# A change to a kernel

A Trainium2 kernel in raw Bass. Each change is traced through the code before it is run; then its result is given, and at the end why.

## The inputs

From the reference program:

~~~python
D_MODEL = 1024
BATCH = 1
SEQ = 1024
DEPTH = 1
DEC_BATCH = 1
DEC_SEQ = 64
PAST_LEN = 512
CHUNK = 64
QBLOCK = 128
EPS = 1e-6
MLA_HEADS = 8
Q_LORA = 256
KV_LORA = 128
NOPE_DIM = 64
ROPE_DIM = 32
V_DIM = 64
QK_DIM = NOPE_DIM + ROPE_DIM
ATT_WIDTH = MLA_HEADS * V_DIM
ROPE_BASE = 10000.0
GM_HEADS = 8
GM_HEAD_DIM = 64
GM_WIDTH = GM_HEADS * GM_HEAD_DIM
GM_CHUNK = 128
MIX_WIDTH = ATT_WIDTH + GM_WIDTH
IN_COLS = Q_LORA + KV_LORA + ROPE_DIM + 2 * GM_WIDTH
N_GROUPS = 4
EXPERTS_PER_GROUP = 8
N_EXPERTS = N_GROUPS * EXPERTS_PER_GROUP
TOP_K = 2
D_EXPERT = 256
MOE_BLOCK = 128
kernel_name = "hymba_mla_gmlp_hmoe_stream_step"
_drawn_inputs = setup_inputs
def setup_inputs(seed: int = 0) -> dict:
    key = jax.random.key(seed)
    ks = iter(jax.random.split(key, 40))
    def nrm(shape, scale):
        return jax.random.normal(next(ks), shape, jnp.float32) * scale
    def gain(shape):
        return 1.0 + nrm(shape, 0.02)
    L, D = DEPTH, D_MODEL
    return {
        "x_prompt": nrm((BATCH, SEQ, D), 1.0),
        "x_sample": nrm((DEC_BATCH, DEC_SEQ, D), 1.0),
        "cache_ckv": nrm((L, DEC_BATCH, PAST_LEN, KV_LORA), 1.0),
        "cache_krope": nrm((L, DEC_BATCH, PAST_LEN, ROPE_DIM), 1.0),
        "c_prompt": nrm((BATCH, D), 1.0),
        "c_sample": nrm((DEC_BATCH, D), 1.0),
        "w_ada": nrm((L, D, 6 * D), 0.3 * D ** -0.5),
        "b_ada": nrm((L, 6 * D), 0.01),
        "g_norm_mix": gain((L, D)),
        "w_in": nrm((L, D, IN_COLS), D ** -0.5),
        "g_q_lat": gain((L, Q_LORA)),
        "w_uq": nrm((L, Q_LORA, MLA_HEADS * QK_DIM), Q_LORA ** -0.5),
        "g_kv_lat": gain((L, KV_LORA)),
        "w_ukv": nrm((L, KV_LORA, MLA_HEADS * (NOPE_DIM + V_DIM)), KV_LORA ** -0.5),
        "g_qnorm": gain((L, QK_DIM)),
        "g_knorm": gain((L, QK_DIM)),
        "g_ln_v": gain((L, GM_WIDTH)),
        "b_ln_v": nrm((L, GM_WIDTH), 0.02),
        "w_spatial": nrm((L, GM_HEADS, GM_CHUNK, GM_CHUNK), GM_CHUNK ** -0.5),
        "b_spatial": gain((L, GM_HEADS, GM_CHUNK)),
        "g_out_attn": gain((L, ATT_WIDTH)),
        "g_out_gmlp": gain((L, GM_WIDTH)),
        "w_out": nrm((L, MIX_WIDTH, D), MIX_WIDTH ** -0.5),
        "g_norm_ffn": gain((L, D)),
        "w_router_group": nrm((L, D, N_GROUPS), D ** -0.5),
        "b_router_group": nrm((L, N_GROUPS), 0.01),
        "w_router_expert": nrm((L, D, N_EXPERTS), D ** -0.5),
        "b_router_expert": nrm((L, N_EXPERTS), 0.01),
        "w_gate_e": nrm((L, N_EXPERTS, D, D_EXPERT), D ** -0.5),
        "w_up_e": nrm((L, N_EXPERTS, D, D_EXPERT), D ** -0.5),
        "w_down_e": nrm((L, N_EXPERTS, D_EXPERT, D), D_EXPERT ** -0.5),
    }
def setup_inputs(seed=0):
    import zlib
    import numpy as np
    out = dict(_drawn_inputs(seed))
    spreads = {}
    factors = {'b_ada': 3.529,
     'g_q_lat': 8.0,
     'g_kv_lat': 7.297,
     'g_qnorm': 8.0,
     'g_knorm': 8.0,
     'g_ln_v': 2.8,
     'b_ln_v': 2.97,
     'b_spatial': 8.0,
     'g_out_attn': 8.0,
     'g_out_gmlp': 8.0,
     'g_norm_ffn': 8.0,
     'b_router_group': 8.0,
     'b_router_expert': 8.0}
    for name, (base, spread) in spreads.items():
        noise = np.random.default_rng([zlib.crc32(name.encode()), seed]).standard_normal(out[name].shape)
        drawn = base * np.exp(spread * noise) if base else spread * noise
        out[name] = __import__('jax').numpy.asarray(drawn.astype(out[name].dtype))
    for name, factor in factors.items():
        out[name] = (out[name] * factor).astype(out[name].dtype)
    return out
~~~

## The kernel

This version passes the check below. Parts that the changes do not touch are left out, as marked.

~~~python
from contextlib import ExitStack
import numpy as np
import concourse.bass as bass
from concourse import mybir
F32 = mybir.dt.float32
BF16 = mybir.dt.bfloat16
I32 = mybir.dt.int32
U32 = mybir.dt.uint32
ALU = mybir.AluOpType
ACT = mybir.ActivationFunctionType
AXX = mybir.AxisListType.X
P = 128
D = 1024
KD = D // P
NT = 8
# ... lines 16 to 24 left out
GW = 512
# ... lines 26 to 34 left out
ADA_COLS = 256
ADA_CHUNKS = 6 * D // ADA_COLS
# ... lines 37 to 43 left out
        self.sem, self.n = sem, 0
# ... lines 45 to 48 left out
    def __call__(self, ins, signal=None):
# ... lines 50 to 53 left out
class Banks:
# ... lines 55 to 64 left out
    def claim(self, pe, tag):
        b, _, before = self.at[tag]
# ... lines 67 to 71 left out
    def read(self, eng, tag):
        b, use, _ = self.at[tag]
# ... lines 74 to 93 left out
def build_in(nc, a, o, ctx):
    def sem(name):
        return nc.alloc_semaphore(name)
    cursor = [(nc.sbuf_base + 63) // 64 * 64]
    def sb(name, shape, dt=F32):
        n = int(np.prod(shape[1:])) * (2 if dt == BF16 else 4)
        t = nc.alloc_sbuf_tensor_at(name, list(shape), dt, offset=cursor[0])
        cursor[0] += (n + 31) // 32 * 32
        assert cursor[0] <= nc.sbuf_usable_end, (name, cursor[0])
        return t
# ... lines 104 to 112 left out
    gm_d = nc.dram_tensor("gmlp_scratch", (TOK, GW), F32).ap()
# ... lines 114 to 130 left out
    ones = sb("ones", [P, P])
# ... lines 132 to 135 left out
    W_in = sb("W_in", [P, KD, LAT + 2 * GW])
    W_out = sb("W_out", [P, KD, D])
    keep_out = cursor[0]
    W_uq = sb("W_uq", [P, 2, H * QK])
    W_ukv = sb("W_ukv", [P, H * (ND + VD)])
    c_in = sb("c_in", [P, 2, KD])
    c_act = sb("c_act", [P, KD, 2])
    A1 = sb("A1", [P, KD, 2])
    ada_w = sb("ada_w", [P, 3, KD, ADA_COLS])
    ada_row = sb("ada_row", [2, 2, ADA_COLS])
    xbuf = sb("xbuf", [P, 2, D])
    xn = sb("xn", [P, D])
    hT = sb("hT", [P, 2, KD, P])
    lat = sb("lat", [P, 2, LAT])
    latn = sb("latn", [P, QL + KVL])
    latT = sb("latT", [P, 3, P])
    u_sb = sb("u_sb", [P, 2, GW])
    gv = sb("gv", [P, GW])
    vrows = sb("vrows", [P, GW])
    qh = sb("qh", [P, H, QK])
    kh = sb("kh", [P, 2, H, QK])
# ... lines 157 to 163 stand in the diff
    sq_q = sb("sq_q", [P, H, QK])
    sq_k = sb("sq_k", [P, H, ND])
    rot = sb("rot", [P, H, RD])
    rot2 = sb("rot2", [P, H, RD])
    krot = sb("krot", [P, RD])
    ctmp = sb("ctmp", [P, RD])
    wsp = sb("wsp", [P, H, P])
    wspT = sb("wspT", [P, H, P])
    ln_g = sb("ln_g", [P, GW])
    ln_b = sb("ln_b", [P, GW])
    rope_q = sb("rope_q", [P, NT, 2 * RD])
    rope_k = sb("rope_k", [P, NT, 2 * RD])
    grope = sb("grope", [P, 2, 2 * RD])
    cck = sb("cck", [P, NC_, KVL + RD])
    st = sb("st", [P, 64])
    cursor[0] = keep_out
    kT = sb("kT", [QK, H, SEQ])
    vall = sb("vall", [P, NT, H * VD])
    qbuf = sb("qbuf", [P, 2, H, QK])
# ... lines 183 to 187 left out
    attn = sb("attn", [P, GW])
# ... lines 189 to 197 left out
    junk_v2 = sb("junk_v2", [P, GW])
# ... lines 199 to 249 left out
    s_ada = [sem(f"ada_chunk_loaded{i}") for i in range(3)]
    s_cache = sem("cache_loaded")
    s_wkv = sem("w_ukv_loaded")
    s_wlat = sem("w_in_lat_loaded")
    s_wgu = sem("w_in_gate_loaded")
    s_wgv = sem("w_in_value_loaded")
    s_wuq = sem("w_uq_loaded")
    s_wout = sem("w_out_loaded")
    s_x = [sem(f"x_loaded{i}") for i in range(2)]
    s_const = sem("pool_constants_ready")
    s_cact = sem("silu_c_ready")
    s_setup2 = sem("constants_ready")
    s_vec = sem("vectors_loaded")
    s_css = sem("cache_square_sums_ready")
    s_cn = sem("cache_normed")
    s_cT = sem("cache_transposed")
    s_fold1 = sem("gains_folded")
    s_wsp = sem("spatial_weights_ready")
    s_lss = sem("latent_square_sums_ready")
# ... lines 269 to 275 stand in the diff
    s_xn = sem("x_normed")
    s_hTa = sem("hT_by_act")
    s_hTv = sem("hT_by_dve")
    s_lat = sem("latents_copied")
    s_latn = sem("latents_normed")
    s_latT = sem("latents_transposed")
    s_proj = sem("projection_done")
    s_sqk = sem("k_squares_and_v_ready")
    s_u = sem("u_ready")
    s_gv = sem("gelu_v_ready")
    s_vr = sem("v_rows_ready")
    s_sqq = sem("q_squares_ready")
    s_kh = sem("k_ready")
    s_qh = sem("q_ready")
    s_gm = sem("gmlp_ready")
    s_out1 = {k: sem(f"stored_{k}") for k in ("lat0", "lat1", "k0", "k1", "v0", "v1", "q", "gm", "vs")}
    f1 = [sem(f"bank_filled{i}") for i in range(8)]
    e1 = [sem(f"bank_freed{i}") for i in range(8)]
    s_end1 = sem("projected")
    s_ms = sem("mean_squares_ready")
    s_rs = sem("reciprocal_roots_ready")
    act_step, dve_step, pool_step = (Signal(sem(f"{n}_step")) for n in ("act", "dve", "pool"))
# ... lines 298 to 303 stand in the diff
    key_order = [kt for t in range(NT + 1) for kt in kvs(t)] + [NT]
    kv_use = lambda kt: [(("kv0", kt), 3), (("kv1", kt), 3)]
    order1 = [(("ada", 0), 1), (("ada", 1), 1), ("vec", 1), (("adaT", 0), 1)]
    for j in range(2, SETUP_ADA):
        order1 += [(("ada", j), 1), (("adaT", j - 1), 1)]
    order1 += [(("adaT", SETUP_ADA - 1), 1), (("xT0", 0), 1), (("xT1", 0), 1), ("cT", 1), ("wsp0", 1), ("wsp1", 1)]
    for t in range(NT + 1):
# ... lines 311 to 326 stand in the diff
    b1 = Banks(psum, f1, e1, order1)
    s_ld2 = {k: [sem(f"{k}_reloaded{i}") for i in range(4 if k == "k" else 2)] for k in ("q", "k", "gm", "x")}
    s_vl = [sem(f"v_reloaded{i}") for i in range(2)]
    s_wr = sem("router_weights_loaded")
    s_qkT = sem("q_and_k_transposed")
    s_keys = sem("key_tile_consumed")
    s_S = [sem(f"scores_ready{i}") for i in range(2)]
    s_nmax = sem("row_max_ready")
    s_prob = sem("probabilities_ready")
    s_PT = sem("probabilities_transposed")
    s_O = sem("attention_accumulated")
    s_Ofree = sem("attention_copied")
    s_mrg = sem("merged_ready")
    s_mT = sem("merged_transposed")
    s_y = sem("out_projection_done")
    s_x2 = sem("residual_ready")
    s_x2sq = sem("residual_square_sum_ready")
    s_yfree = sem("out_projection_read")
    s_h2 = sem("ffn_input_ready")
# ... lines 346 to 367 left out
    def beside(s, h):
# ... lines 369 to 386 left out
    def uses(work, s, _):
# ... lines 388 to 396 left out
    for s, t in enumerate(seq):
        for h in range(H):
            order2 += [(("PT", t, h, j), 1) for j in range((len(blocks(t)) + 3) // 4)]
            for work in beside(s, h):
# ... lines 401 to 437 left out
    def bcast(ap, shape):
        return ap.broadcast_to(list(shape))
    def ada_rows(j):
        if j in END_ADA:
            c = (j - END_ADA[0]) * ADA_COLS
            return xn[0:2, c:c + ADA_COLS]
        return ada_row[0:2, j % 2, :]
    def store_tail(sp, s):
        t = seq[s]
        R = ROWS[t]
        sp.wait_ge(s_x2, s + 1)
        sp.dma_start(x2_d[P * t:P * t + R], x_att[:R, s % 2]).then_inc(s_st2[f"x2_{s % 2}"], 16)
        sp.wait_ge(s_h2, s + 1)
        sp.dma_start(h2_d[P * t:P * t + R], h2[:R]).then_inc(s_st2["h2"], 16)
    @block.sync
    def _(sp):
        sp.dma_start(c_in[:, 0, :], w["c_prompt"][0].rearrange("(p k) -> p k", k=KD)).then_inc(s_c, 16)
        sp.dma_start(c_in[:, 1, :], w["c_sample"][0].rearrange("(p k) -> p k", k=KD)).then_inc(s_c, 16)
# ... lines 456 to 462 stand in the diff
        win = w_in.rearrange("(k p) n -> p k n", p=P)
        ada(0)
        sp.dma_start(cck[:, :, 0:KVL], w["cache_ckv"][0, 0].rearrange("(c p) n -> p c n", p=P)).then_inc(s_cache, 16)
        sp.dma_start(cck[:, :, KVL:KVL + RD], w["cache_krope"][0, 0].rearrange("(c p) n -> p c n", p=P)).then_inc(s_cache, 16)
        ada(1)
        sp.dma_start(W_ukv[:], w["w_ukv"][0]).then_inc(s_wkv, 16)
        ada(2)
        x_load(0)
        for j in range(3, SETUP_ADA):
            ada(j)
        x_load(1)
        sp.dma_start(W_in[:, :, 0:LAT], win[:, :, 0:LAT]).then_inc(s_wlat, 16)
        sp.dma_start(W_in[:, :, LAT:LAT + GW], win[:, :, LAT:LAT + GW]).then_inc(s_wgu, 16)
        sp.dma_start(W_uq[:], w["w_uq"][0].rearrange("(k p) n -> p k n", p=P)).then_inc(s_wuq, 16)
        sp.dma_start(W_in[:, :, LAT + GW:], win[:, :, LAT + GW:]).then_inc(s_wgv, 16)
        def store_kv(kt):
            R = P if kt != SAMPLE else DEC
            order = key_order.index(kt) + 1
# ... lines 481 to 485 left out
        def store_gm(t):
# ... lines 487 to 491 left out
            sp.dma_start(gm_d[P * t:P * t + R], gm[:R]).then_inc(s_out1["gm"], 16)
        for t in range(NT + 1):
# ... lines 494 to 500 left out
            if t < NT:
                for j in loop_ada(t):
                    ada(j)
                if t == 0:
                    sp.wait_ge(s_const, 3)
# ... lines 506 to 514 left out
            if t == NT:
                for j in END_ADA[:3]:
                    ada(j)
            sp.wait_ge(s_qh, t + 1)
            sp.dma_start(q_d[P * t:P * t + R], qh[:R].rearrange("p h n -> p (h n)")).then_inc(s_out1["q"], 16)
        for j in END_ADA[3:]:
            ada(j)
        store_kv(NT)
        store_gm(NT)
        for k, m in (("lat0", 2 * (NT // 2 + 1)), ("lat1", 2 * (NT // 2)), ("k0", (NT + 2 + NC_) // 2), ("k1", (NT + 1 + NC_) // 2), ("v0", (NT + 2 + NC_) // 2), ("v1", (NT + 1 + NC_) // 2), ("q", NT + 1), ("gm", NT + 1), ("vs", 1)):
            sp.wait_ge(s_out1[k], 16 * m)
        sp.wait_ge(s_zst, 16 * NT)
        sp.sem_inc(s_end1, 1)
# ... lines 528 to 551 left out
        for s, t in enumerate(seq):
# ... lines 553 to 557 left out
            sp.dma_start(merged[:R, s % 2, GW:], gm_d[P * t:P * t + R]).then_inc(s_ld2["gm"][s % 2], 16)
# ... lines 559 to 567 left out
        sp.sem_inc(s_end2, 1)
# ... lines 569 to 614 left out
        sp.sem_inc(s_end4, 1)
# ... lines 616 to 620 left out
    def _(g):
        do = Serial(g, pool_step)
        do(g.memset(vecs[:], 0.0))
        g.sem_inc(s_const, 1)
        do(g.memset(ident[:], 0.0))
        do(g.affine_select(out=ident[:], in_=ident[:], compare_op=ALU.not_equal, fill=1.0, base=0, pattern=[[-1, P]], channel_multiplier=1))
        g.sem_inc(s_const, 1)
# ... lines 628 to 631 left out
        do(g.affine_select(out=tri[:], in_=tri[:], compare_op=ALU.is_gt, fill=0.0, base=0, pattern=[[1, P]], channel_multiplier=-1))
        do(g.memset(ones[:], 1.0))
        do(g.memset(mhalf[:], -0.5))
        do(g.memset(zeros[:], 0.0))
        g.sem_inc(s_const, 1)
        n_roots = 0
        def rstd(dst, src):
            nonlocal n_roots
            n_roots += 1
            g.wait_ge(s_ms, n_roots)
            do(g.tensor_scalar(dst, src, EPS, None, ALU.add))
            g.tensor_tensor(dst, dst, mhalf[:dst.shape[0], 0:dst.shape[1]], ALU.pow).then_inc(s_rs, 1)
        rstd(st[:, 16:20], st[:, 8:12])
        rstd(st[:, 2:3], st[:, 0:1])
        for t in range(NT + 1):
            R = ROWS[t]
            rstd(st[:R, 14:16], st[:R, 12:14])
            if t < NT:
                r = ROWS[t + 1]
                n = (t + 1) % 2
                rstd(st[:r, 2 + n:3 + n], st[:r, n:n + 1])
            for _ in kvs(t):
                rstd(st[:P, 32:40], st[:P, 32:40])
            if t:
                rstd(st[:P, 41:42], st[:P, 41:42])
            rstd(st[:R, 50:51], st[:R, 49:50])
            rstd(st[:R, 52:60], st[:R, 52:60])
        rstd(st[:DEC, 32:40], st[:DEC, 32:40])
        rstd(st[:DEC, 41:42], st[:DEC, 41:42])
        g.sem_inc(s_end1, 1)
# ... lines 662 to 665 left out
        g.sem_inc(s_setup2, 1)
        for s, t in enumerate(seq):
            if s:
                r = ROWS[seq[s - 1]]
                rstd(st2[:r, 42:43], st2[:r, 42:43])
            if s >= 2:
                r = ROWS[seq[s - 2]]
                rstd(st2[:r, 41:42], st2[:r, 40:41])
        rstd(st2[:, 42:43], st2[:, 42:43])
        for s in (LAST - 1, LAST):
            rstd(st2[:ROWS[seq[s]], 41:42], st2[:ROWS[seq[s]], 40:41])
        g.wait_ge(s_tab, 1)
        def gather(b, par, start):
# ... lines 679 to 682 left out
            g.sem_inc(s_idx, 1)
# ... lines 684 to 690 left out
        do.off = 0
# ... lines 692 to 694 left out
        def overflow(j):
# ... lines 696 to 699 left out
            g.sem_inc(s_idx, 1)
            g.indirect_dma_start(xg[:, 0], None, h2_d, bass.IndirectOffsetOnAxis(gi[:, 0:1].bitcast(U32), 0)).then_inc(s_xg[0], 16)
        overflow_blocks(g, n_ov, overflow)
        g.wait_ge(s_end4, 1)
        for t in range(NT + 1):
            R = ROWS[t]
            if t >= YBUF:
                g.wait_ge(s_yo, t - YBUF + 1)
            for k, dst in enumerate((y1b, y2b)):
                g.indirect_dma_start(dst[:R, t % YBUF], None, yb_d, bass.IndirectOffsetOnAxis(pos_i2[:R, k, t:t + 1].bitcast(U32), 0)).then_inc(s_g1[t % YBUF], 16)
    @block.tensor
    def _(pe):
        mm = nc.tensor.matmul
        tr = lambda out, in_, r: nc.tensor.transpose(out, in_, ident[:r, :r])
        def ada(j):
            pe.wait_ge(s_ada[j % 3], 16 * (j // 3 + 1))
            if j == 0:
                pe.wait_ge(s_cact, 1)
            ps = b1.claim(pe, ("ada", j))
            for k in range(KD):
# ... lines 720 to 730 stand in the diff
            R = P if kt != SAMPLE else DEC
            lhs = latT_c[:, kt - 9, :] if kt >= 9 else latT[:, 2, :R]
            for half in range(2):
                ps = b1.claim(pe, (f"kv{half}", kt))
                ins = mm(ps[:R, :], lhs, W_ukv[:, half * 512:(half + 1) * 512], start=True, stop=True)
                b1.full(ins, (f"kv{half}", kt))
        def xT_(t):
            R = ROWS[t]
            pe.wait_ge(s_xn, t + 1)
            for half in range(2):
                ps = b1.claim(pe, (f"xT{half}", t))
                for j in range(4):
                    k = 4 * half + j
                    ins = tr(ps[:, j * P:j * P + R], xn[:R, k * P:(k + 1) * P], R)
                b1.full(ins, (f"xT{half}", t))
        def proj(t, name, c0, n):
            R = ROWS[t]
            ps = b1.claim(pe, (name, t))
            for k in range(KD):
                ins = mm(ps[:R, 0:n], hT[:, t % 2, k, :R], W_in[:, k, c0:c0 + n], start=(k == 0), stop=(k == KD - 1))
            b1.full(ins, (name, t))
        def mix(t):
# ... lines 753 to 756 left out
            ps = b1.claim(pe, ("mix", t))
            for h in range(H):
                ins = mm(ps[:R, h * 64:(h + 1) * 64], wspT[:R, h, :R], vrows[:R, h * 64:(h + 1) * 64], start=True, stop=True)
            b1.full(ins, ("mix", t))
        for j in range(SETUP_ADA):
            ada(j)
            if j == 1:
                pe.wait_ge(s_const, 2)
# ... lines 765 to 767 left out
            if j:
                adaT([j - 1])
        adaT([SETUP_ADA - 1])
        xT_(0)
        pe.wait_ge(s_cn, 1)
        ps = b1.claim(pe, "cT")
        for c in range(NC_):
            ins = tr(ps[:, c * P:(c + 1) * P], cn[:, c, :], P)
        b1.full(ins, "cT")
        pe.wait_ge(s_params, 16 * 3)
        for half in range(2):
            ps = b1.claim(pe, f"wsp{half}")
            for j in range(4):
                ins = tr(ps[:, j * P:(j + 1) * P], wsp[:, 4 * half + j, :], P)
            b1.full(ins, f"wsp{half}")
        for t in range(NT + 1):
            R = ROWS[t]
            pe.wait_ge(s_hTa, t + 1)
            pe.wait_ge(s_hTv, t + 1)
            if t == 0:
                pe.wait_ge(s_wlat, 16)
            proj(t, "lat", 0, LAT)
            if t == 0:
                pe.wait_ge(s_cT, 1)
# ... lines 792 to 799 stand in the diff
            pe.wait_ge(s_latn, t + 1)
            ps = b1.claim(pe, ("latT", t))
            for j in range(3):
                ins = tr(ps[:, j * P:j * P + R], latn[:R, j * P:(j + 1) * P], R)
            b1.full(ins, ("latT", t))
            if t < NT:
# ... lines 806 to 816 stand in the diff
                pe.wait_ge(s_fold1, 2)
            for half in range(2):
                ps = b1.claim(pe, (f"q{half}", t))
                n = H * QK // 2
                for k in range(2):
                    ins = mm(ps[:R, 0:n], latT[:, k, :R], W_uq[:, k, half * n:(half + 1) * n], start=(k == 0), stop=(k == 1))
                b1.full(ins, (f"q{half}", t))
        for j in END_ADA[:2]:
            ada(j)
        kv(NT)
        mix(NT)
        for j in END_ADA[2:]:
            ada(j)
        adaT(END_ADA)
        pe.wait_ge(s_end1, 4)
        pe.wait_ge(s_fold, 1)
        pe.wait_ge(s_setup2, 1)
        nk, nv = 0, [0, 0]
        def S(s, h):
# ... lines 836 to 844 left out
            for c0 in range(0, n, 512):
# ... lines 846 to 849 left out
                ins = mm(out[:R, 0:m], qT[:, s % 2, h, :R], kT[:, h, k0 + c0:k0 + c0 + m], start=True, stop=not masked)
                if masked:
                    ins = mm(out[:R, m - DEC:m], mask_l[0:1, :R], mask_r[0:1, :], start=False, stop=True)
# ... lines 853 to 863 left out
        def O(s, h):
# ... lines 865 to 873 left out
            for b, r in bl:
                ins = mm(psum[7][:R, h * VD:(h + 1) * VD], probT[:r, u % 2, b, :R], vall[:r, slot0(t) + b, h * VD:(h + 1) * VD],
# ... lines 876 to 887 left out
        def out_(s, part):
# ... lines 889 to 894 left out
            for k in range(first, end):
                ins = mm(psum[6][:R, :], mT[:, k, :R], W_out[:, k, half * 512:(half + 1) * 512], start=(k == 0), stop=(k == KD - 1))
# ... lines 897 to 907 left out
        def router(s):
# ... lines 909 to 914 left out
            for k in range(KD):
                ins = mm(ps[:R, 0:NG + NE], h2T[:, k, :R], w_r[:, k, :], start=(k == 0), stop=(k == KD - 1))
# ... lines 917 to 950 left out
        for s in range(len(seq)):
            for h in range(H):
# ... lines 953 to 955 left out
                for name, of, part in beside(s, h):
# ... lines 957 to 973 left out
        mm(psum[0][:, 0:(NT + 1) * NE], tri[:], flat, start=True, stop=True)
        mm(psum[1][:, 0:(NT + 1) * NE], ones[:], flat, start=True, stop=True).then_inc(s_rank, 1)
        for k in range(2):
            pe.wait_ge(s_hot, k + 1)
            for t in range(NT + 1):
                R = ROWS[t]
                ins = mm(psum[2][:, 0:2 * NB], onehot[:R, k, t, :], bhot[:R, k, t].rearrange("p a b -> p (a b)"),
# ... lines 981 to 991 left out
        def gu(b, slot, nth):
# ... lines 993 to 995 left out
            for k in range(KD):
                mm(psum[2][:, 0:DE], xT[:, k, :], WG[:, slot, k, :], start=(k == 0), stop=(k == KD - 1))
            for k in range(KD):
                ins = mm(psum[3][:, 0:DE], xT[:, k, :], WU[:, slot, k, :], start=(k == 0), stop=(k == KD - 1))
# ... lines 1000 to 1005 left out
        def down(b, slot):
# ... lines 1007 to 1010 left out
            for half in range(2):
                for k in range(2):
                    ins = mm(psum[5 + half][:], hidT[:, k, :], WD[:, slot, k, half * 512:(half + 1) * 512], start=(k == 0), stop=(k == 1))
# ... lines 1014 to 1039 left out
        R = ROWS[seq[s]]
# ... lines 1041 to 1043 left out
    def _(act):
        do = Serial(act, act_step)
# ... lines 1046 to 1051 left out
        act.wait_ge(s_const, 1)
# ... lines 1053 to 1057 left out
        do(A(c_act[:].rearrange("p k v -> p v k"), c_in[:], ACT.Silu), Signal(s_cact))
# ... lines 1059 to 1063 left out
        act.dma_start(ln_g[:], bcast(w["g_ln_v"], [P, GW])).then_inc(s_params, 16)
        act.dma_start(ln_b[:], bcast(w["b_ln_v"], [P, GW])).then_inc(s_params, 16)
        def done(ins, sem):
            ins.then_inc(sem, 1)
        def kv(kt):
# ... lines 1069 to 1081 left out
            act.sem_inc(s_sqk, 1)
        def x_squares(t):
            R = ROWS[t]
            act.wait_ge(s_x[t % 2], 16 * (t // 2 + 1))
            do(A(junk[:R], xbuf[:R, t % 2], ACT.Square, scale=D ** -0.5, accum_out=st[:R, t % 2:t % 2 + 1]), sig[id(s_ss)])
        def hT_half(t):
            R = ROWS[t]
            v = prompt_or_sample(t)
            if t == 0:
                act.wait_ge(s_A1, 1)
            ps = b1.read(act, ("xT1", t))
            for j in range(4):
                k = 4 + j
                ins = A(hT[:, t % 2, k, :R], ps[:, j * P:j * P + R], ACT.Identity, bias=modT[:, k, v:v + 1], scale=A1[:, k, v:v + 1])
                if j < 3:
                    do(ins)
                else:
                    ins.then_inc(b1.free(("xT1", t)), 1)
            act.wait_ge(b1.free(("xT1", t)), b1.at[("xT1", t)][2] + 1)
            act.sem_inc(s_hTa, 1)
        def ada(j):
            ps = b1.read(act, ("ada", j))
            if j >= 2 and j not in END_ADA:
                act.wait_ge(s_modT, j - 1)
# ... lines 1106 to 1112 stand in the diff
                act.wait_ge(s_cache, 32)
                for c in range(NC_):
                    do(A(junk[:, 0:KVL], cck[:, c, 0:KVL], ACT.Square, scale=KVL ** -0.5, accum_out=st[:, 8 + c:9 + c]))
                act.sem_inc(s_css, 1)
            if j == 3:
                x_squares(0)
        hT_half(0)
        for t in range(NT + 1):
            R = ROWS[t]
            ps = b1.read(act, ("lat", t))
            if t >= 2:
                act.wait_ge(s_out1[f"lat{t % 2}"], 32 * (t // 2))
                act.wait_ge(s_kh, key_order.index(t - 2) + 1)
            done(A(lat[:R, t % 2], ps[:R, 0:LAT], ACT.Copy), b1.free(("lat", t)))
            act.wait_ge(b1.free(("lat", t)), b1.at[("lat", t)][2] + 1)
            act.sem_inc(s_lat, 1)
            if t:
                act.wait_ge(s_latn, t)
            do(A(junk[:R, 0:QL], lat[:R, t % 2, 0:QL], ACT.Square, scale=QL ** -0.5, accum_out=st[:R, 12:13]))
            do(A(junk[:R, 0:KVL], lat[:R, t % 2, QL:QL + KVL], ACT.Square, scale=KVL ** -0.5, accum_out=st[:R, 13:14]))
            act.sem_inc(s_lss, 1)
            if t < NT:
                x_squares(t + 1)
            for kt in kvs(t):
                kv(kt)
            ps = b1.read(act, ("u", t))
            if t >= 2:
                act.wait_ge(s_gm, t - 1)
            done(A(u_sb[:R, t % 2], ps[:R, :], ACT.Gelu_apprx_tanh), b1.free(("u", t)))
            act.wait_ge(b1.free(("u", t)), b1.at[("u", t)][2] + 1)
            act.sem_inc(s_u, 1)
            if t < NT:
                hT_half(t + 1)
            ps = b1.read(act, ("gv", t))
            if t:
                act.wait_ge(s_vr, t)
            done(A(gv[:R], ps[:R, :], ACT.Gelu_apprx_tanh), b1.free(("gv", t)))
# ... lines 1150 to 1156 stand in the diff
            for half in range(2):
                ps = b1.read(act, (f"q{half}", t))
                done(A(sq_q[:R, 4 * half:4 * half + 4], ps[:R, 0:384].rearrange("p (h n) -> p h n", n=QK), ACT.Square), b1.free((f"q{half}", t)))
            for half in range(2):
                act.wait_ge(b1.free((f"q{half}", t)), b1.at[(f"q{half}", t)][2] + 1)
            act.sem_inc(s_sqq, 1)
        for j in END_ADA[:2]:
            ada(j)
        kv(NT)
        for j in END_ADA[2:]:
            ada(j)
        act.sem_inc(s_end1, 1)
        act.wait_ge(s_end1, 4)
        nk = 0
        def turn(tag, half, dst, r, par=0):
            ps = b2.read(act, tag)
            src = ps[:QK, :].rearrange("p (h n) -> p h n", n=P)[:, :, :r]
            if dst is None:
                ins = A(qT[:, par, 4 * half:4 * half + 4, :r], src, ACT.Copy, scale=gqk[0:QK, 0:1])
# ... lines 1176 to 1180 left out
        def prep(s):
            t = seq[s]
            for kt in key_tiles[t]:
# ... lines 1184 to 1186 left out
                act.sem_inc(s_keys, 1)
# ... lines 1188 to 1191 left out
            act.sem_inc(s_qkT, 1)
# ... lines 1193 to 1205 left out
        for s in range(len(seq)):
            for h in range(H):
# ... lines 1208 to 1210 left out
                for name, of, _ in beside(s, h):
# ... lines 1212 to 1215 left out
        act.sem_inc(s_end2, 1)
        act.wait_ge(s_end2, 4)
        for v in range(2):
# ... lines 1219 to 1221 left out
            act.sem_inc(s_gmr, 1)
# ... lines 1223 to 1225 left out
        act.sem_inc(s_ry, 1)
# ... lines 1227 to 1253 left out
                b = i * 2 + (2 + u)
                silu(b + 1)
                xT_half(b + 2)
                y_half(b, u, i * 16 + 16)
        for b in range(NE - 2, NE):
            if b + 1 < NE:
                silu(b + 1)
            y_half(b, b % 2, 16 * (b // 2))
        n_ov = act.value_load(ovf_i[0:1, MAXOV:MAXOV + 1], min_val=0, max_val=MAXOV)
        def overflow(j):
            b = j + NE
            xT_half(b)
            silu(b)
            y_half(b, 0, j * 16 + 16 * (NE // 2))
        overflow_blocks(act, n_ov, overflow)
    @block.vector
    def _(dve):
        do = Serial(dve, dve_step)
        V = nc.vector
# ... lines 1273 to 1281 stand in the diff
            b, _, before = banks.at[tag]
            nread[tag] = nread.get(tag, 0) + 1
            dve.wait_ge(banks.free(tag), before + nread[tag] + (others.get(tag[0] if isinstance(tag, tuple) else tag, 0)))
        nread = {}
        others = {"kv0": 2, "kv1": 2, "q0": 1, "q1": 1}
# ... lines 1287 to 1292 stand in the diff
            tag = ("adaT", js[0])
            n = 2 * len(js)
            c = 2 * js[0]
            ps = b1.read(dve, tag)
# ... lines 1297 to 1306 stand in the diff
            R = ROWS[t]
            v = prompt_or_sample(t)
            ps = b1.read(dve, ("xT0", t))
            for k in range(4):
                ins = V.tensor_scalar(hT[:, t % 2, k, :R], ps[:, k * P:k * P + R], A1[:, k, v:v + 1], modT[:, k, v:v + 1], ALU.mult, ALU.add)
                if k < 3:
                    do(ins)
                else:
                    last_read(ins, ("xT0", t))
            signal(s_hTv)
        def turn(dst, src, table, pt, R, n):
            C = bcast(table[:R, pt:pt + 1, 0:RD], [R, n, RD])
            half = RD // 2
            do(V.tensor_tensor(rot[:R, 0:n], src, C, ALU.mult))
            for i in range(2):
                Sn = bcast(table[:R, pt:pt + 1, RD + half * i:RD + half * (i + 1)], [R, n, half])
                do(V.tensor_tensor(rot2[:R, 0:n, half * i:half * (i + 1)], src[:, :, half * (1 - i):half * (2 - i)], Sn, ALU.mult))
            do(V.tensor_tensor(dst, rot[:R, 0:n], rot2[:R, 0:n], ALU.add))
        def kv(kt):
            R = P if kt != SAMPLE else DEC
            n = key_order.index(kt)
            if kt >= 9:
                kr = cck[:R, kt - 9:kt - 8, KVL:KVL + RD]
                pt = kt - 9
            else:
                kr = lat[:R, kt % 2:kt % 2 + 1, QL + KVL:LAT]
                pt = kt if kt < NT else NC_
            turn(krot[:R].unsqueeze(1), kr, rope_k, pt, R, 1)
            do(V.tensor_tensor_reduce(ctmp[:R], kr[:, 0, :], kr[:, 0, :], 1.0, 0.0, ALU.mult, ALU.add, st[:R, 30:31]))
# ... lines 1336 to 1342 stand in the diff
                ps = b1.read(dve, (f"kv{half}", kt))
                v = ps[:R].rearrange("p (h n) -> p h n", n=ND + VD)[:, :, 0:ND]
                last_read(V.tensor_tensor(kh[:R, n % 2, 4 * half:4 * half + 4, 0:ND], v,
                                          bcast(st[:R, 32 + 4 * half:36 + 4 * half].unsqueeze(2), [R, 4, ND]), ALU.mult), (f"kv{half}", kt))
            do(V.tensor_tensor(kh[:R, n % 2, :, ND:], bcast(krot[:R].unsqueeze(1), [R, H, RD]), bcast(st[:R, 32:40].unsqueeze(2), [R, H, RD]), ALU.mult))
            signal(s_kh)
        for j in range(SETUP_ADA):
            ada([j])
            if j == 1:
                dve.wait_ge(s_css, 1)
                rstd()
                for c in range(NC_):
                    do(V.tensor_scalar(cn[:, c, :], cck[:, c, 0:KVL], st[:, 16 + c:17 + c], None, ALU.mult))
                signal(s_cn)
            if j == 3:
                x_norm(0)
        do(V.tensor_scalar(A1[:], modT[:, 8:16, :], 1.0, None, ALU.add))
        do(V.tensor_tensor(A1[:], A1[:], bcast(vT[:, R_G1:R_G1 + 8].unsqueeze(2), [P, KD, 2]), ALU.mult))
        signal(s_A1)
        hT_half(0)
        ps = b1.read(dve, "cT")
# ... lines 1364 to 1369 left out
        do(V.tensor_tensor(rope_k[:], rope_q[:], bcast(grope[:, 1:2, :], [P, NT, 2 * RD]), ALU.mult))
        do(V.tensor_tensor(rope_q[:], rope_q[:], bcast(grope[:, 0:1, :], [P, NT, 2 * RD]), ALU.mult))
        def late_constants():
            dve.wait_ge(s_params, 16 * 3)
            for half in range(2):
                ps = b1.read(dve, f"wsp{half}")
                last_read(V.tensor_copy(wspT[:, 4 * half:4 * half + 4, :], ps[:].rearrange("p (h n) -> p h n", n=P)), f"wsp{half}")
            do(V.memset(wspT[DEC:P, :, 0:DEC], 0.0))
            signal(s_wsp)
            dve.wait_ge(s_wuq, 16)
            for k in range(2):
                do(V.tensor_scalar(W_uq[:, k], W_uq[:, k], vT[:, R_GQL + k:R_GQL + k + 1], None, ALU.mult))
            signal(s_fold1)
        def mix(t):
            R = ROWS[t]
            ps = b1.read(dve, ("mix", t))
            if t:
                dve.wait_ge(s_out1["gm"], 16 * t)
# ... lines 1388 to 1410 stand in the diff
            signal(s_latT)
# ... lines 1412 to 1422 stand in the diff
            signal(s_vr)
# ... lines 1424 to 1430 stand in the diff
                ps = b1.read(dve, (f"q{half}", t))
                last_read(V.tensor_tensor(qh[:R, 4 * half:4 * half + 4], ps[:R, 0:384].rearrange("p (h n) -> p h n", n=QK),
# ... lines 1433 to 1438 stand in the diff
                    dve.wait_ge(s_wout, 16)
                do(V.tensor_scalar(W_out[:, k], W_out[:, k], vT[:, R_GOA + k:R_GOA + k + 1], None, ALU.mult))
        kv(NT)
        mix(NT)
        ada(END_ADA)
        signal(s_end1)
        dve.wait_ge(s_end1, 4)
        do(V.tensor_tensor(gqk[0:ND], vT[0:ND, R_GQ:R_GQ + 1], vT[0:ND, R_GK:R_GK + 1], ALU.mult))
        do(V.memset(gqk[ND:QK], 1.0))
        do(V.tensor_scalar(gqk[0:QK], gqk[0:QK], QK ** -0.5, None, ALU.mult))
        do(V.tensor_scalar(A2T[:], modT[:, 32:40, :], 1.0, None, ALU.add))
        do(V.tensor_tensor(A2T[:], A2T[:], bcast(vT[:, R_G2:R_G2 + 8].unsqueeze(2), [P, KD, 2]), ALU.mult))
        signal(s_fold)
        perm = lambda ap: ap.rearrange("p (k q) -> p q k", q=P)
        rows_a = [(gate_a, A2, B2), [bc_next[:, j] for j in range(3)]]
        rows_of = lambda s: rows_a[0 if seq[s] == SAMPLE else 1]
        def residual(s, half):
            R = ROWS[seq[s]]
# ... lines 1457 to 1460 left out
            if half:
                dve.wait_ge(s_ld2["x"][s % 2], 16 * (s // 2 + 1))
                do(V.tensor_tensor(x_att[:R, s % 2], x_att[:R, s % 2], tmp2[:R], ALU.add))
                signal(s_x2)
        def tail_norm(s):
            R = ROWS[seq[s]]
            dve.wait_ge(s_x2sq, s + 1)
            rstd()
# ... lines 1469 to 1471 left out
            do(V.tensor_tensor(perm(h2[:R]), tmp2[:R].rearrange("p (q k) -> p q k", k=KD), rows_of(s)[2][:R].rearrange("p (q k) -> p q k", k=KD), ALU.add))
# ... lines 1473 to 1481 left out
        def router(s):
# ... lines 1483 to 1487 left out
            last_read(V.tensor_tensor(logits[:R, t, :], ps[:R, 0:NG + NE], b_r[:R], ALU.add), ("rt", t), b2)
# ... lines 1489 to 1528 left out
        def attention_rows(s):
            t = seq[s]
            R, c = ROWS[t], sums(s)
            if nkeys(t) > 512:
                do(V.tensor_tensor(st2[:R, c:c + 8], st2[:R, c:c + 8], st2[:R, c + 8:c + 16], ALU.add))
# ... lines 1534 to 1538 left out
            do(V.tensor_tensor_reduce(junk_v2[:R], attn[:R], attn[:R], 1.0 / GW, 0.0, ALU.mult, ALU.add, st2[:R, 42:43]))
            rstd()
            do(V.tensor_scalar(merged[:R, s % 2, 0:GW], attn[:R], st2[:R, 42:43], None, ALU.mult))
            dve.wait_ge(s_ld2["gm"][s % 2], 16 * (s // 2 + 1))
# ... lines 1543 to 1560 left out
        for s in range(len(seq)):
            for h in range(H):
# ... lines 1563 to 1565 left out
                for job in beside(s, h):
# ... lines 1567 to 1578 left out
        dve.sem_inc(s_end2, 2)
# ... lines 1580 to 1590 left out
        do(TS(rt[:, 19, 0, :], iota_f[:, 0:EG], -1.0, float(EG), ALU.mult, ALU.add))
# ... lines 1592 to 1597 left out
        do(V.tensor_reduce(T(6), big[:].rearrange("p t (e g) -> p t e g", g=NG), AXX, ALU.add))
        first_max(T(7), T(6), col(8), EG, desc(EG))
        do(TS(T(9), T(7), NEG, None, ALU.mult))
        do(TT(T(9), T(9), T(6), ALU.add))
# ... lines 1602 to 1608 left out
        do(TT(E[:], E1[:], E2[:], ALU.add))
        signal(s_E)
        dve.wait_ge(s_ry, 1)
        do(V.tensor_reduce(col(12), T(1, NG), AXX, ALU.add))
        do(TS(col(13), col(3), 1.0, None, ALU.add))
# ... lines 1614 to 1619 left out
        for t in range(1, NTT):
            do(TT(base[:, t, :], base[:, t - 1, :], big2[:, t - 1, :], ALU.add))
        do(TT(cnt[:, 0, :], base[:, NT, :], big2[:, NT, :], ALU.add))
        do(TT(base[:], base[:], psum[0][:, 0:NTT * NE].rearrange("p (t e) -> p t e", e=NE), ALU.add))
        do(TS(cmp_[:, 0, 0:MAXOV], iota_f[:, 0:MAXOV], float(P), float(P), ALU.mult, ALU.add))
        do(V.tensor_copy(thr[:], cmp_[:, 0, 0:MAXOV]))
        do(TT(cmp_[:], bcast(cnt[:, 0, :].unsqueeze(2), [P, NE, MAXOV]), bcast(thr[:].unsqueeze(1), [P, NE, MAXOV]), ALU.is_gt))
        do(V.tensor_reduce(cnt[:, 1, :], cmp_[:], AXX, ALU.add))
# ... lines 1628 to 1631 left out
        while k < NE:
            do(V.tensor_copy(cnt[:, dst, 0:k], cnt[:, src, 0:k]))
            do(TT(cnt[:, dst, k:], cnt[:, src, k:], cnt[:, src, 0:NE - k], ALU.add))
# ... lines 1635 to 1639 left out
        do(TS(cnt[:, 6, :], cnt[:, 4, :], float(NE - 1), float(P), ALU.add, ALU.mult))
# ... lines 1641 to 1643 left out
        do(TT(big[:], big[:], base[:], ALU.add))
        do(TT(big[:], big[:], bcast(cnt[:, 5:6, :], [P, NTT, NE]), ALU.add))
        for kk, Ek in enumerate((E1, E2)):
            do(TT(big2[:], big[:], Ek[:], ALU.mult))
            do(V.tensor_reduce(posf[:, kk, :], big2[:], AXX, ALU.add))
# ... lines 1649 to 1662 left out
        do(V.tensor_reduce(ovf[:, 0:MAXOV], cmp_[:].rearrange("p e j -> p j e"), AXX, ALU.add))
# ... lines 1664 to 1720 left out
        for t in range(NT + 1):
# ... lines 1722 to 1727 left out
            do(V.tensor_tensor(y1b[:R, p], y1b[:R, p], y2b[:R, p], ALU.add))
            do(V.tensor_tensor(y1b[:R, p], y1b[:R, p], gate_m[:R, v], ALU.mult))
            do(V.tensor_tensor(x2_all[:R, t], y1b[:R, p], x2_all[:R, t], ALU.add))
# ... lines 1731 to 1735 left out
_OUTS = [(1, SEQ, D), (1, DEC, D), (1, 1, SEQ, KVL), (1, 1, SEQ, RD), (1, 1, DEC, KVL), (1, 1, DEC, RD), (1, 1, DEC, GW)]
# ... lines 1737 to 1757 left out
~~~

## The check

Each version is built for the chip and then run in the instruction-level simulator with its race detector on. The run must end, and the outputs must be finite and agree with the reference within bounds. A version can fail by a data race, a semaphore race, a deadlock, NaN or inf, wrong values, a read of memory that it has not written, or a refusal by the build. The simulator fills memory that was never written with NaN and refuses most reads of bytes that still belong to an earlier tile.

## Change 1, to the kernel above

~~~diff
--- before.py
+++ after.py
@@ -157,7 +157,7 @@
     vh = sb("vh", [P, 2, H, VD])
     gm = sb("gm", [P, GW])
     junk = sb("junk", [P, D])
-    junk_v = sb("junk_v", [P, GW])
+    ada_acc = sb("ada_acc", [P, 2, ADA_COLS])
     zeros = sb("zeros", [P, D // 2])
     cn = sb("cn", [P, NC_, P])
     latT_c = sb("latT_c", [P, NC_, P])
@@ -269,7 +269,7 @@
     s_rx = sem("router_exponents_ready")
     s_ry = sem("router_exponentials_ready")
     s_A1 = sem("mix_scale_ready")
-    s_arow = sem("ada_rows_ready")
+    s_aused = [sem(f"ada_chunk_used{i}") for i in range(3)]
     s_modT = sem("ada_columns_ready")
     s_rope = sem("rotary_tables_loaded")
     s_ss = sem("x_square_sum_ready")
@@ -298,6 +298,7 @@
     SETUP_ADA = 8
     def loop_ada(t):
         return [SETUP_ADA + 2 * t, SETUP_ADA + 2 * t + 1] if t < NT // 2 else [SETUP_ADA + NT // 2 + t]
+    DVE_ADA = [loop_ada(t)[-1] for t in range(NT)]
     END_ADA = list(range(SETUP_ADA + NT + NT // 2, ADA_CHUNKS))
     def kvs(t):
         return ([9 + t] if t < NC_ else []) + ([t - 1] if t else [])
@@ -311,16 +312,14 @@
         order1 += [(("lat", t), 1)]
         for kt in kvs(t):
             order1 += kv_use(kt)
-        if t:
-            order1 += [(("adaT", loop_ada(t - 1)[0]), 1)]
         order1 += [(("u", t), 1), (("latT", t), 1)]
         if t < NT:
             order1 += [(("xT0", t + 1), 1), (("xT1", t + 1), 1)]
         if t:
-            order1 += [(("mix", t - 1), 1)]
+            order1 += [(("mix", t - 1), 1), (("adaT", loop_ada(t - 1)[0]), 1)]
         order1 += [(("gv", t), 1)]
         if t < NT:
-            order1 += [(("ada", j), 1) for j in loop_ada(t)]
+            order1 += [(("ada", j), 1) for j in loop_ada(t)[:-1]]
         order1 += [(("q0", t), 2), (("q1", t), 2)]
     order1 += [(("ada", j), 1) for j in END_ADA[:2]] + kv_use(NT) + [(("mix", NT), 1)]
     order1 += [(("ada", j), 1) for j in END_ADA[2:]] + [(("adaT", END_ADA[0]), 1)]
@@ -456,7 +455,7 @@
         ada_src = w_ada.rearrange("(p k) n -> p k n", k=KD)
         def ada(j):
             if j >= 3:
-                sp.wait_ge(s_arow, j - 2)
+                sp.wait_ge(s_aused[j % 3], j // 3)
             sp.dma_start(ada_w[:, j % 3], ada_src[:, :, j * ADA_COLS:(j + 1) * ADA_COLS]).then_inc(s_ada[j % 3], 16)
         def x_load(t):
             sp.dma_start(xbuf[:ROWS[t], t % 2], x_rows[t]).then_inc(s_x[t % 2], 16)
@@ -720,11 +719,16 @@
                 ins = mm(ps[0:2, 0:ADA_COLS], c_act[:, k, :], ada_w[:, j % 3, k, :], start=(k == 0), stop=(k == KD - 1))
             b1.full(ins, ("ada", j))
         def adaT(js):
-            pe.wait_ge(s_arow, js[-1] + 1)
+            for j in js:
+                pe.wait_ge(s_aused[j % 3], j // 3 + 1)
             ps = b1.claim(pe, ("adaT", js[0]))
             for i, j in enumerate(js):
                 for n in range(ADA_COLS // P):
                     c = 2 * (2 * i + n)
+                    if j in DVE_ADA:
+                        for v in range(2):
+                            ins = mm(ps[:, c + v:c + v + 1], ada_acc[:, v, n * P:(n + 1) * P], ones[:, 0:1], start=True, stop=True)
+                        continue
                     ins = tr(ps[:, c:c + 2], ada_rows(j)[:, n * P:(n + 1) * P], 2)
             b1.full(ins, ("adaT", js[0]))
         def kv(kt):
@@ -792,8 +796,6 @@
                 pe.wait_ge(s_fold1, 1)
             for kt in kvs(t):
                 kv(kt)
-            if t:
-                adaT(loop_ada(t - 1))
             if t == 0:
                 pe.wait_ge(s_wgu, 16)
             proj(t, "u", LAT, GW)
@@ -806,11 +808,14 @@
                 xT_(t + 1)
             if t:
                 mix(t - 1)
+                if t == 1:
+                    pe.wait_ge(s_const, 3)
+                adaT(loop_ada(t - 1))
             if t == 0:
                 pe.wait_ge(s_wgv, 16)
             proj(t, "gv", LAT + GW, GW)
             if t < NT:
-                for j in loop_ada(t):
+                for j in loop_ada(t)[:-1]:
                     ada(j)
             pe.wait_ge(s_latT, t + 1)
             if t == 0:
@@ -1106,7 +1111,7 @@
             ins = A(ada_rows(j), ps[0:2, 0:ADA_COLS], ACT.Copy)
             done(ins, b1.free(("ada", j)))
             act.wait_ge(b1.free(("ada", j)), b1.at[("ada", j)][2] + 1)
-            act.sem_inc(s_arow, 1)
+            act.sem_inc(s_aused[j % 3], 1)
         for j in range(SETUP_ADA):
             ada(j)
             if j == 1:
@@ -1150,7 +1155,7 @@
             act.wait_ge(b1.free(("gv", t)), b1.at[("gv", t)][2] + 1)
             act.sem_inc(s_gv, 1)
             if t < NT:
-                for j in loop_ada(t):
+                for j in loop_ada(t)[:-1]:
                     ada(j)
             if t:
                 act.wait_ge(s_qh, t)
@@ -1273,9 +1278,10 @@
         mark = {}
         def signal(s):
             dve.sem_inc(s, 1)
-        def rstd(n=[0]):
+        def rstd(beside=0, n=[0]):
             n[0] += 1
             dve.sem_inc(s_ms, 1)
+            ada_products(beside)
             dve.wait_ge(s_rs, n[0])
         def last_read(ins, tag, banks=b1):
             ins.then_inc(banks.free(tag), 1)
@@ -1287,6 +1293,7 @@
         def lat_norm(R, lat_ap, dst_q, dst_c, sq, sc):
             do(V.tensor_scalar(dst_q, lat_ap[:, 0:QL], sq, None, ALU.mult))
             do(V.tensor_scalar(dst_c, lat_ap[:, QL:QL + KVL], sc, None, ALU.mult))
+        dve.wait_ge(s_cact, 1)
         ps = b1.read(dve, "vec")
         last_read(V.tensor_copy(vT[:, 0:NVEC], ps[:, 0:NVEC]), "vec")
         def ada(js):
@@ -1297,10 +1304,32 @@
             last_read(V.tensor_tensor(modT[:, c:c + n, :], ps[:, 0:2 * n].rearrange("p (n v) -> p n v", v=2),
                                       bcast(vT[:, R_BADA + c:R_BADA + c + n].unsqueeze(2), [P, n, 2]), ALU.add), tag)
             dve.sem_inc(s_modT, len(js))
+        ada_at = [0, 0, 0, 0]
+        def ada_products(n):
+            for _ in range(n):
+                t, i = ada_at[0] // (2 * KD), ada_at[0] % (2 * KD)
+                if t >= ada_at[3]:
+                    return
+                j, k, v = DVE_ADA[t], i // 2, i % 2
+                if i == 0:
+                    dve.wait_ge(s_ada[j % 3], 16 * (j // 3 + 1))
+                chunk, c = ada_w[:, j % 3, k, :], c_act[:, k, v:v + 1]
+                if k == 0:
+                    ins = V.tensor_scalar(ada_acc[:, v], chunk, c, None, ALU.mult)
+                else:
+                    dve.wait_ge(dve_step.sem, ada_at[1 + v])
+                    ins = V.scalar_tensor_tensor(ada_acc[:, v], chunk, c, ada_acc[:, v], ALU.mult, ALU.add)
+                ins.then_inc(dve_step.sem, 1)
+                dve_step.n += 1
+                ada_at[1 + v] = dve_step.n
+                ada_at[0] += 1
+                if i == 2 * KD - 1:
+                    dve.wait_ge(dve_step.sem, dve_step.n)
+                    dve.sem_inc(s_aused[j % 3], 1)
         def x_norm(t):
             R = ROWS[t]
             dve.wait_ge(s_ss, t + 1)
-            rstd()
+            rstd(2)
             do(V.tensor_scalar(xn[:R], xbuf[:R, t % 2], st[:R, 2 + t % 2:3 + t % 2], None, ALU.mult))
             signal(s_xn)
         def hT_half(t):
@@ -1336,7 +1365,7 @@
             dve.wait_ge(s_sqk, n + 1)
             do(V.tensor_reduce(st[:R, 32:40], sq_k[:R], AXX, ALU.add))
             do(V.tensor_scalar(st[:R, 32:40], st[:R, 32:40], st[:R, 30:31], 1.0 / QK, ALU.add, ALU.mult))
-            rstd()
+            rstd(4)
             if n >= 2:
                 dve.wait_ge(s_out1[f"k{n % 2}"], 16 * (n // 2))
             for half in range(2):
@@ -1388,23 +1417,21 @@
             last_read(V.tensor_tensor(gm[:R].rearrange("p (h n) -> p h n", n=64), ps[:R].rearrange("p (h n) -> p h n", n=64),
                                       bcast(vT[:R, R_BSP:R_BSP + 8].unsqueeze(2), [R, H, 64]), ALU.add), ("mix", t))
             do(V.tensor_tensor(gm[:R], gm[:R], u_sb[:R, t % 2], ALU.mult))
-            do(V.tensor_tensor_reduce(junk_v[:R], gm[:R], gm[:R], 1.0 / GW, 0.0, ALU.mult, ALU.add, st[:R, 41:42]))
-            rstd()
+            do(V.tensor_tensor_reduce(u_sb[:R, t % 2], gm[:R], gm[:R], 1.0 / GW, 0.0, ALU.mult, ALU.add, st[:R, 41:42]))
+            rstd(2)
             do(V.tensor_scalar(gm[:R], gm[:R], st[:R, 41:42], None, ALU.mult))
             signal(s_gm)
         for t in range(NT + 1):
             R = ROWS[t]
             dve.wait_ge(s_lss, t + 1)
-            rstd()
+            rstd(2)
             lat_norm(R, lat[:R, t % 2], latn[:R, 0:QL], latn[:R, QL:], st[:R, 14:15], st[:R, 15:16])
             signal(s_latn)
             if t < NT:
                 x_norm(t + 1)
             for kt in kvs(t):
                 kv(kt)
-            if t:
-                ada(loop_ada(t - 1))
-            else:
+            if t == 0:
                 late_constants()
             ps = b1.read(dve, ("latT", t))
             last_read(V.tensor_copy(latT[:, :, :R], ps[:, 0:3 * P].rearrange("p (k n) -> p k n", n=P)[:, :, :R]), ("latT", t))
@@ -1412,11 +1439,14 @@
             if t < NT:
                 hT_half(t + 1)
             if t:
+                ada_products(2 * KD)
                 mix(t - 1)
+                ada(loop_ada(t - 1))
+            ada_at[3] = min(t + 1, NT)
             dve.wait_ge(s_gv, t + 1)
             do(V.bn_stats(st[:R, 42:48], gv[:R]))
             do(V.bn_aggr(st[:R, 48:50], st[:R, 42:48]))
-            rstd()
+            rstd(2)
             do(V.tensor_scalar(gv[:R], gv[:R], st[:R, 48:49], st[:R, 50:51], ALU.subtract, ALU.mult))
             do(V.tensor_tensor(vrows[:R], gv[:R], ln_g[:R], ALU.mult))
             do(V.tensor_tensor(vrows[:R], vrows[:R], ln_b[:R], ALU.add))
@@ -1424,7 +1454,7 @@
             dve.wait_ge(s_sqq, t + 1)
             do(V.tensor_reduce(st[:R, 52:60], sq_q[:R], AXX, ALU.add))
             do(V.tensor_scalar(st[:R, 52:60], st[:R, 52:60], 1.0 / QK, None, ALU.mult))
-            rstd()
+            rstd(4)
             if t:
                 dve.wait_ge(s_out1["q"], 16 * t)
             for half in range(2):
@@ -1433,6 +1463,7 @@
                                           bcast(st[:R, 52 + 4 * half:56 + 4 * half].unsqueeze(2), [R, 4, QK]), ALU.mult), (f"q{half}", t))
             turn(qh[:R, :, ND:], qh[:R, :, ND:], rope_q, t if t < NT else NC_, R, H)
             signal(s_qh)
+            ada_products(4)
             if t:
                 k = t - 1
                 if k == 0:
~~~

### Trace

1. Hunks in order.
- `junk_v` [P,512] becomes `ada_acc` [P,2,256].
- `s_arow` becomes three semaphores `s_aused`.
- `DVE_ADA` is added.
- `order1` moves `adaT` behind `mix` and drops each tile's last `ada`.
- SP's chunk wait is keyed by `j % 3`.
- PE `adaT` waits per chunk and sums `ada_acc` against `ones` for DVE chunks. Its call moves behind `mix`, with an `s_const` wait at t=1. PE and ACT skip the last chunk of each tile.
- DVE: `rstd(beside)`, an `s_cact` wait, `ada_products`, `u_sb` as the discarded output in `mix`, `ada` moved behind `mix`, and new product counts.

2. Chunk lists. `loop_ada(0..3)` = [8,9], [10,11], [12,13], [14,15]; t=4..7 give [16], [17], [18], [19]. So `DVE_ADA` = [9,11,13,15,16,17,18,19] and `END_ADA` = 20..23. ACT and PE keep 0..8, 10, 12, 14 and 20..23. All 24 are covered once.

3. Space. `junk_v` was 512*4 = 2048 bytes and `ada_acc` is 2*256*4 = 2048, so later offsets stay put. No printed line still names `junk_v` or `s_arow`; left-out lines cannot be checked.

4. Can two engines' increments of one `s_aused` be confused? Residue 0 holds chunks 0,3,6 (ACT), 9 (DVE), 12 (ACT), 15 (DVE), 18 (DVE), 21 (ACT). SP issues chunk j only after `sp.wait_ge(s_aused[j % 3], j // 3)`: chunk 9 needs 3, which is chunks 0, 3 and 6. DVE's use of 9 waits `s_ada[0]` >= 64, so its increment follows all three. Chunk 12 needs value 4, hence DVE's increment; PE then waits 80 and ACT increments after PE. Each increment therefore causally follows the previous one. Residues 1 and 2 work alike: 16 waits `s_ada[1]` >= 96, with six loads (1,4,7,10,13,16). Final values are 8 each; `adaT(END_ADA)` asks 7, 8, 8, 8 for 20..23. This also protects the `ada_w` slot.

5. `ada_products` by hand. `ada_at[3]` starts at 0, so `t >= ada_at[3]` returns at once during setup and before tile 0's gate. After `hT_half(1)` at t=0 it becomes 1. Tile 0 then issues 2 (gv), 4 (q) and 4 (after `s_qh`), so 10 of 16. Tile 1 adds 2 after lat, 2 in `x_norm(2)`, then up to 4 per `kv`, reaching 16; at i=15 DVE waits its whole step count and increments `s_aused[0]`. Further calls return because 1 >= 1. At t=7 the limit is 8, and at t=8 it stays `min(9,8)` = 8. When `ada_at[0]` is 128, the return precedes `DVE_ADA[8]`, so there is no index error. `ada_products(2 * KD)` guarantees completion in a tile with fewer slots.

6. Same-engine hazards. The Trainium skill's Vector page warns that back-to-back DVE instructions do not make a read-after-write safe without a semaphore. For k>0, `dve.wait_ge(dve_step.sem, ada_at[1 + v])` waits for the previous product of that v; the other v's in-flight product touches other bytes. Increments on `dve_step` all come from the DVE queue, strict FIFO, so value n means product n. `dve_step.n += 1` keeps the shared counter aligned with later `do` calls, though Serial's body is left out.

7. Does the next chunk overwrite `ada_acc` under PE? Products for chunk 11 can start only after `ada_at[3]` = 2, set after DVE `ada([8,9])`. That call reads tag `("adaT", 8)` through `b1.read`, so PE's last matmul has completed, and matmuls complete in order. The overwrite at k=0 is ordered.

8. PE arithmetic. `ada_acc[:, v, n*P:(n+1)*P]` is [128,128] stationary and `ones[:, 0:1]` [128,1] moving, giving one column per v: the partition sum of w*c already summed over k. That equals the former accumulation over `KD` matmuls. Columns are c = 2*(2*i+n)+v: chunk 8 fills 0..3, chunk 9 fills 4..7, and DVE reads `ps[:, 0:2*n]` = 8. For js=[16] it is 0..3 of 4. Each `start=True` clears bits in the bank, not data, and nothing accumulates across groups, so packing transposes with matmuls is safe. `ones` precedes Pool's third `s_const` increment, and PE waits 3 at t=1, the first use. fp32 operands sit in SBUF and the output in PSUM.

9. Operand legality and inputs. `scalar_tensor_tensor` takes two SBUF inputs starting at partition 0 and a [P,1] SBUF scalar at partition 0: one quadrant, no hang rule. `c_act` is covered by DVE's `s_cact` wait, `ada_w` by `s_ada`. The k=0 product writes every byte of its v half before it is read.

10. Bank order. For t=1, PE claims lat, kv, u, latT, xT0, xT1, mix(0), adaT(8), gv, ada(10), q0, q1. `order1` lists the same. At t=4, `loop_ada(4)[:-1]` is empty in `order1`, PE and ACT. DVE reads latT, xT0, mix, adaT, q0, q1, also in PE's order.

11. Deadlock. SP ends tile t with `sp.wait_ge(s_qh, t + 1)`, so in tile t all DVE work through q of t-1 is past. Chunk 12 at t=2 needs chunk 9, finished by DVE in tile 1; 14 needs 11 (tile 2); 16 needs 13 (tile 3); 18 needs 15 (tile 4); 19 needs 16 (tile 5). At t=8, chunk 22 needs 19, finished before `mix(7)`, which needs no later SP transfer. In the other direction, DVE's gv stage at tile t waits for chunk `DVE_ADA[t]`, issued by SP in tile t behind lines 494 to 500, left out. Printed waits on DVE there would have to be on `s_vr` or later of the same tile to close a cycle; none is visible. PE's `adaT` waits for products that DVE has issued by the end of its `kv` calls, before latT and xT0, and PE issued its own `kv` matmuls earlier.

12. `ada_row`. ACT writes 8, 10, 12, 14 all into slot 0. `ada(10)` waits `s_modT` >= 9; DVE raises it from 8 to 10 in tile 1 before waiting `s_gv` 2, after chunk 8 was transposed and read. ACT signals that `s_gv` before reaching `ada(10)`, so no cycle.

13. `u_sb` as discarded output. `mix(t)` multiplies `gm` by `u_sb[:R, t % 2]` first, waited by `do`, then overwrites it with 512 columns. ACT rewrites that half at t+2 only after `act.wait_ge(s_gm, t - 1)`, with t-1 counting the use two tiles earlier. Closed.

14. Pool's `rstd` sequence is unchanged; the products between `s_ms` and `s_rs` touch neither `st` nor `mhalf`. Moving `ada` behind `mix` leaves `modT` columns 16 and up unused until the end of phase one.

15. Weighing. No fault was found. The riskiest new access is DVE rewriting `ada_acc` for the next chunk while PE sums it, closed by `ada(loop_ada(t - 1))` before `ada_at[3] = min(t + 1, NT)`. Remaining doubt lies in left-out SP lines and Serial's body. The forecast is a pass.

Verdict before the run: it passes the check (chance of passing: 86 in 100).

### Result

The version passed the check.

## Why change 1 passed

A near version failed with a data race:

~~~text
RaceCondition: Single-core race (core 0)
WRITE(ada_acc_86) without proper synchronization with prior op READ(ada_acc_86) which is PE instruction #192, but this WRITE is only synchronized with PE instructions through #162.
Prior Instruction I-1575 :  PE Matmult out=[dt.float32@bank3_set+4:[[512, 128], [1, 1]]] in=[dt.float32@ones_61_set:[[128, 128], [1, 1]], dt.float32@ada_acc_86_set:[[512, 128], [1, 128]]] start_tensor_calc=True stop_tensor_calc=True tile_size=(128, 128) tile_position=(0, 0) 
[cut]
~~~

From that version to this one:

~~~diff
--- before.py
+++ after.py
@@ -1305,9 +1305,9 @@
                                       bcast(vT[:, R_BADA + c:R_BADA + c + n].unsqueeze(2), [P, n, 2]), ALU.add), tag)
             dve.sem_inc(s_modT, len(js))
-        ada_at = [len(DVE_ADA) * 2 * KD, 0, 0]
+        ada_at = [0, 0, 0, 0]
         def ada_products(n):
             for _ in range(n):
                 t, i = ada_at[0] // (2 * KD), ada_at[0] % (2 * KD)
-                if t >= NT:
+                if t >= ada_at[3]:
                     return
                 j, k, v = DVE_ADA[t], i // 2, i % 2
@@ -1430,8 +1430,4 @@
             if t < NT:
                 x_norm(t + 1)
-            if t:
-                ada_products(t * 2 * KD - ada_at[0])
-            else:
-                ada_at[0] = 0
             for kt in kvs(t):
                 kv(kt)
@@ -1444,6 +1440,8 @@
                 hT_half(t + 1)
             if t:
+                ada_products(2 * KD)
                 mix(t - 1)
                 ada(loop_ada(t - 1))
+            ada_at[3] = min(t + 1, NT)
             dve.wait_ge(s_gv, t + 1)
             do(V.bn_stats(st[:R, 42:48], gv[:R]))
@@ -1466,4 +1464,5 @@
             turn(qh[:R, :, ND:], qh[:R, :, ND:], rope_q, t if t < NT else NC_, R, H)
             signal(s_qh)
+            ada_products(4)
             if t:
                 k = t - 1
~~~

The place most easily broken is the reuse of `ada_acc`. DVE rewrites both halves for the next chunk, while PE's `adaT` sums the old ones in a call that now stands behind `mix`.

`if t >= ada_at[3]: return` keeps it right, with `ada_at[3] = min(t + 1, NT)` placed after `ada(loop_ada(t - 1))`. That `ada` reads the bank PE filled, so PE's matmuls over `ada_acc` are complete before the limit rises. In tile 1, chunk 9 reaches 16 products and further calls return. Chunk 11 begins only after chunk 9 has been summed and read.

The near version had only `if t >= NT`. It finished the chunk with `ada_products(t * 2 * KD - ada_at[0])` before the `kv` calls. The `rstd(4)` inside `kv` then ran on into the next chunk and wrote `ada_acc` before DVE had waited for `adaT`.

The message names this kind of pair: a WRITE to `ada_acc_86` against a PE matmul reading `ones_61` and `ada_acc_86`, with the writer synchronised only through PE #162 and not #192. Output offset 4 with the unshifted `ada_acc` fits the second chunk of a two-chunk `adaT`, if offsets count elements. Likely that is chunk 9 against one of chunk 11's products, but the cut message does not name the write.

The trace in hindsight. The forecast was right. Step 7 decided it: the limit reaches 2 only after DVE's `ada([8,9])`, so chunk 11 cannot overwrite chunk 9's sums early. The near version's race confirms that this was the real risk.

The recount agrees: 2+4+4 = 10 products in tile 0, then 2+2 and the last 2 in `kv` make 16. Each `s_aused` ends at 8, and `adaT(END_ADA)` asks 7, 8, 8, 8.

Steps 3, 6 and 11 leaned on left-out lines: other uses of the old names, Serial's body, and SP's lines before its chunk loads. The pass settles these for the build and the simulator: no stale name, no miscount and no cycle. It settles nothing about the chip.

To carry over. When spare work on one engine fills a single accumulator that another engine reads, check that the next round's first write cannot be issued before a wait implying that read is complete. Check every call site that can advance the work, not only the one that finishes a round.
